# A change to a kernel

A Trainium2 kernel in raw Bass. Each change is traced through the code before it is run; then its result is given, and at the end why.

## The inputs

From the reference program:

~~~python
D_MODEL = 1024
BATCH = 1
SEQ = 512
DEPTH = 2
GRID_W = 64
CTX_LEN = 256
EPS = 1e-6
ROPE_BASE = 10000.0
HEAD_DIM = 64
SWA_HEADS = 6
SWA_KV_HEADS = 2
SWA_WINDOW = 128
SWA_BLOCK = 128
GDN_HEADS = 6
GDN_DK = 64
GDN_DV = 64
GDN_CONV = 5
GDN_CHUNK = 64
MLA_HEADS = 4
MLA_Q_RANK = 192
MLA_KV_RANK = 128
MLA_NOPE = 64
MLA_ROPE = 32
MLA_V = 64
MLA_BLOCK = 128
D_MIX = SWA_HEADS * HEAD_DIM + GDN_HEADS * GDN_DV + MLA_HEADS * MLA_V
GDN_QKV = 2 * GDN_HEADS * GDN_DK + GDN_HEADS * GDN_DV
PROJ_SPLITS = (SWA_HEADS * HEAD_DIM, SWA_KV_HEADS * HEAD_DIM, SWA_KV_HEADS * HEAD_DIM,
               GDN_QKV, GDN_HEADS * GDN_DV, 4 * GDN_HEADS,
               MLA_Q_RANK, MLA_KV_RANK, MLA_ROPE)
D_PROJ = sum(PROJ_SPLITS)
N_EXPERTS = 64
MOE_TOP_K = 8
MOE_GROUPS = 8
MOE_TOPK_GROUPS = 4
D_EXPERT = 256
D_SHARED = 256
ROUTED_SCALE = 2.5
MOE_BLOCK = 128
kernel_name = "hybrid_dit_hymba_swa_gdn_mla_moe"
~~~

The reference program's inputs, by name, type and shape:

~~~text
x: float32 [1, 512, 1024]
c: float32 [1, 1024]
ctx: float32 [1, 256, 1024]
c_ctx: float32 [1024]
ada_w: float32 [2, 1024, 6144]
ada_b: float32 [2, 6144]
mix_norm_pre: float32 [2, 1024]
mix_norm_post: float32 [2, 1024]
ffn_norm_pre: float32 [2, 1024]
ffn_norm_post: float32 [2, 1024]
w_in: float32 [2, 1024, 2552]
w_out: float32 [2, 1024, 1024]
swa_sink: float32 [2, 6]
gdn_conv_w: float32 [2, 5, 1152]
gdn_a_log: float32 [2, 2, 6]
gdn_dt_bias: float32 [2, 2, 6]
gdn_norm_w: float32 [2, 64]
mla_q_norm: float32 [2, 192]
mla_w_uq: float32 [2, 192, 384]
mla_kv_norm: float32 [2, 128]
mla_w_ukv: float32 [2, 128, 512]
router_w: float32 [2, 1024, 64]
router_bias: float32 [2, 64]
expert_w_gate: float32 [2, 64, 1024, 256]
expert_w_up: float32 [2, 64, 1024, 256]
expert_w_down: float32 [2, 64, 256, 1024]
shared_w_gate: float32 [2, 1024, 256]
shared_w_up: float32 [2, 1024, 256]
shared_w_down: float32 [2, 256, 1024]
~~~

## The kernel

This version passes the check below. Parts that the changes do not touch are left out, as marked.

~~~python
import numpy as np
import concourse.bass as bass
from concourse import mybir
from contextlib import ExitStack
F32 = mybir.dt.float32
I32 = mybir.dt.int32
ACT = mybir.ActivationFunctionType
ALU = mybir.AluOpType
AX = mybir.AxisListType
P = 128
D = 1024
DK = D // P
NLAYER = 2
SEQ, CTXN = 512, 256
NLT, NT = SEQ // P, (SEQ + CTXN) // P
NTOK = NT * P
EPS = 1e-6
GRID_W = 64
SWA_H, SWA_KV, HD = 6, 2, 64
GH = 6
MH, MNOPE, MROPE = 4, 64, 32
# ... lines 22 to 27 left out
W_VB = SWA_KV * HD + 4 * GH
# ... lines 29 to 31 left out
GCH = 3 * GH * HD
# ... lines 33 to 45 left out
def shape_constants():
    parts, at = {}, {}
# ... lines 48 to 68 left out
    def rope(dim):
        half = dim // 2
# ... lines 71 to 89 left out
        at[k] = (n, n + v.shape[1])
# ... lines 91 to 96 left out
def small_layout():
    at, n = {}, 0
    for k, w in COLS + ROWS:
        at[k] = (n, n + w)
        n += w
    return at, n
class Chain:
    def __init__(self, eng, sem):
        self.eng, self.sem, self.n = eng, sem, 0
    def __call__(self, ins):
        ins.then_inc(self.sem, 1)
        self.n += 1
        self.eng.wait_ge(self.sem, self.n)
# ... lines 110 to 119 left out
class Arena:
    def __init__(self, tensor, words):
        self.tensor, self.words, self.used = tensor, words, []
    def take(self, stack, name, shape, dt=F32, place=None):
        n = int(np.prod(shape[1:]))
        n += n % 2
        if place is None:
            at = 0
            for a, b in sorted(self.used):
                if a - at >= n:
                    break
                at = max(at, b)
        else:
            at = place
# ... lines 134 to 145 left out
ARENA_WORDS = 53200
# ... lines 147 to 151 left out
def build(nc, A, out):
# ... lines 153 to 163 left out
    with outer:
        arena = Arena(outer.enter_context(nc.sbuf_tensor("arena", [P, ARENA_WORDS], F32)), ARENA_WORDS)
        sbuf = arena.take
        psum = outer.enter_context(nc.psum_tensor("psum", [P, 8, 512], F32))
# ... lines 168 to 173 left out
        def cst(name, a=0, b=None):
            lo, hi = C_AT[name]
            return const[:, lo + a:(lo + b if b is not None else hi)]
        def par(l, name, a=0, b=None):
            lo, hi = S_AT[name]
            return small[:, l, lo + a:(lo + b if b is not None else hi)]
# ... lines 180 to 259 left out
        def make_rows(l, tag, kinds, rows):
            st, S = ExitStack(), Sems(nc, f"rows{tag}{l}")
            n_items = 2 * len(kinds)
            with st:
                col = sbuf(st, "col", [P, len(kinds), 2, DK])
                diag = sbuf(st, "diag", [P, 2, D])
                step, diag_ready, bcast, copied = S("step"), S("diag_ready"), S("bcast"), S("copied")
                with nc.Block() as block:
                    @block.vector
                    def _(dve):
                        ch = Chain(dve, step)
                        for j, (slot, gain, plus) in enumerate(kinds):
                            src = mod[:, l, slot * DK:(slot + 1) * DK, :].rearrange("p k s -> p s k")
# ... lines 273 to 304 left out
        def carve(block):
            at = [0]
# ... lines 307 to 319 left out
        def phase_front(l, nq, vb, featroom, lateroom, X):
# ... lines 321 to 323 left out
            feat, gqT, gkT = early(NT, GCH), early(3, NTOK), early(3, NTOK)
            sqT, skT, mqT, mkT, mv = late(3, NTOK), late(NTOK), late(MH, NTOK), late(MH, NTOK), late(NT, MH, HD)
# ... lines 326 to 336 left out
            with st:
# ... lines 338 to 361 left out
                sq_done, ms_done, rstd, step, h_ready, turned, cols_ready, lo_ready, hi_ready = (
# ... lines 363 to 366 left out
                prod, out_done, set_up, astep = S("prod"), S("out_done"), S("set_up"), S("astep")
# ... lines 368 to 377 left out
                with nc.Block() as block:
# ... lines 379 to 428 left out
                    def _(act):
# ... lines 430 to 434 left out
                        def evict_chan(j, s):
# ... lines 436 to 439 left out
                            nc.scalar.copy(chan[:, j, a:a + w], bank(n, w)).then_inc(out_done, 1)
# ... lines 441 to 445 left out
                        def take_feat(j):
                            act.wait_ge(ch_turned, j + 1)
                            b = 2 * (j % 2)
                            flat = psum[:, b:b + 2, :].rearrange("p b n -> p (b n)")[:, 0:NTOK]
                            nc.scalar.copy(feat[:, :, j * P:(j + 1) * P], flat.rearrange("p (i n) -> p i n", n=P)).then_inc(feat_ready, 1)
                        def evict_tok(i, c):
# ... lines 452 to 454 left out
                            if c == 0:
# ... lines 456 to 460 left out
                                nc.scalar.copy(p_[:, O_CKV:W_PATT], ps[:, W_VB + SWA_KV * HD:]).then_inc(out_done, 1)
# ... lines 462 to 466 left out
                            else:
                                nc.scalar.activation(z_[:, Z_A:], ps[:, 0:GH * HD - Z_A], ACT.Silu).then_inc(z_ready, 1)
                                nc.scalar.copy(p_[:, O_CQ:O_CKV], ps[:, GH * HD - Z_A:]).then_inc(out_done, 1)
                        def square_unit(i):
                            if i >= 2:
                                act.wait_ge(fss_done, i - 1)
                            nc.scalar.activation(sqf[:, i % 2], feat[:, i, 0:NQK], ACT.Square).then_inc(fsq_done, 1)
                        def take_unit(i):
                            act.wait_ge(u_turned, i + 1)
                            b = 2 * (i % 2)
                            flat = psum[:, b:b + 2, :].rearrange("p b n -> p (b n)")
                            nc.scalar.copy(gqT[:, :, i * P:(i + 1) * P], flat[:, 0:384].rearrange("p (m n) -> p m n", n=P))
                            nc.scalar.copy(gkT[:, :, i * P:(i + 1) * P], flat[:, 384:768].rearrange("p (m n) -> p m n", n=P)).then_inc(u_out, 1)
# ... lines 480 to 487 left out
                        def take_latent(i):
# ... lines 489 to 496 left out
                            nc.scalar.copy(skT[:, sl], psum[:, 0, 3 * P:4 * P]).then_inc(copied1, 1)
                        def take_heads(i):
# ... lines 499 to 502 left out
                            nc.scalar.copy(mkT[0:MQ, :, sl], psum[0:MQ, 1, :].rearrange("p (m n) -> p m n", n=P)).then_inc(copied2, 1)
# ... lines 504 to 548 left out
                    def _(dve):
# ... lines 550 to 597 left out
                        for i in range(NT):
# ... lines 599 to 601 left out
                            nc.vector.tensor_tensor(v, v, nrm[:, i].unsqueeze(2).to_broadcast([P, 12, HD]), ALU.mult).then_inc(unit_done, 1)
# ... lines 603 to 615 left out
                        for i in range(NT):
# ... lines 617 to 638 left out
                            nc.vector.scalar_tensor_tensor(out=cn[:, QR:QR + KVR], in0=p_[:, O_CKV:O_KR], scalar=ss[:, i, 1:2],
                                                           in1=par(l, "kv_norm"), op0=ALU.mult, op1=ALU.mult).then_inc(cn_done, 1)
# ... lines 641 to 656 left out
                            nc.vector.tensor_copy(km[:, :, MNOPE:MQ], kr[:, :].unsqueeze(1).to_broadcast([P, MH, MROPE])).then_inc(qk_done, 1)
                            dve.wait_ge(qk_done, i + 1)
                    @block.tensor
                    def _(pe):
# ... lines 661 to 768 left out
                        turn_latent(NT - 1)
                        up(NT - 1)
# ... lines 771 to 777 stand in the diff
                    swa = h < SWA_H
                    if i >= NLT:
# ... lines 780 to 785 left out
            NU = len(units)
            blocks = [(0, b) for b in range(4, 12)] + [(1, b) for b in range(4)] if l == 0 else [(1, b) for b in range(4, 12)]
            EVERY = NU // len(blocks)
            OUT, MOD = 6, 7
            st, S = ExitStack(), Sems(nc, f"at{l}")
            with st:
# ... lines 792 to 794 left out
                nb = sbuf(st, "nb", [P, 2])
                es = sbuf(st, "es", [P, 4, 2])
                den = sbuf(st, "den", [P, 4])
# ... lines 798 to 803 stand in the diff
                cat_out = S("cat_out")
                step, scored, nb_done, exp_done, turned, et_done, pv_done, out_done = (
                    S("step"), S("scored"), S("nb_done"), S("exp_done"), S("turned"), S("et_done"), S("pv_done"), S("out_done"))
# ... lines 807 to 809 left out
                with nc.Block() as block:
                    @block.sync
                    def _(sp):
# ... lines 813 to 816 left out
                        for h in range(SWA_H + MH):
                            sp.wait_ge(out_done, (h + 1) * nq)
                            a = h * HD if h < SWA_H else (SWA_H + GH + h - SWA_H) * HD
                            sp.dma_start(cat_dram[0:nq * P, a:a + HD].rearrange("(i p) n -> p i n", p=P), cat[:, :, a:a + HD]).then_inc(cat_out, 16)
                        sp.wait_ge(cat_out, 16 * (SWA_H + MH))
                    @block.tensor
                    def _(pe):
                        def score(u):
# ... lines 825 to 827 left out
                            if swa:
                                g, j = h // 3, h % 3
                                q, k = sqT[:, j, i * P:(i + 1) * P], kz[:, g]
                            else:
                                q, k = mqT[0:MQ, h - SWA_H, i * P:(i + 1) * P], mkT[0:MQ, h - SWA_H, :]
# ... lines 833 to 842 left out
                        def values(u):
# ... lines 844 to 847 left out
                            for c, kt in enumerate(keys):
                                v = vb[:, kt, (h // 3) * HD:(h // 3 + 1) * HD] if swa else mv[:, kt, h - SWA_H, :]
                                last = nc.tensor.matmul(psum[:, OUT, (u % 2) * HD:(u % 2 + 1) * HD], ET[:, u % 2, c * P:(c + 1) * P], v,
                                                        start=(c == 0), stop=(c == len(keys) - 1))
                            last.then_inc(pv_done, 1)
                        def product(n):
                            pe.wait_ge(wa_in[n % 2], 16 * (n // 2) + 16)
                            if n:
                                pe.wait_ge(mod_stored, n)
                            else:
                                pe.wait_ge(mod_zeroed, 1)
                            mod_product(wa[:, n % 2], MOD).then_inc(mod_prod, 1)
# ... lines 860 to 865 stand in the diff
                            n, at = u // EVERY, u % EVERY
                            if u + 1 < NU:
                                score(u + 1)
                            if n < len(blocks) and at == 1:
                                product(n)
                            if n < len(blocks) and at == 3:
                                turn_row(n)
# ... lines 873 to 878 stand in the diff
                        ch = Chain(dve, step)
                        def bias(u):
# ... lines 881 to 892 left out
                            m, o = mx[:, u % 2:u % 2 + 1], nb[:, u % 2:u % 2 + 1]
                            if swa:
                                ch(nc.vector.tensor_scalar(m, m, HD ** -0.5, par(l, "sink", h, h + 1), ALU.mult, ALU.max))
# ... lines 896 to 904 left out
                        def write(u):
                            h, i = units[u][0:2]
                            c = h * HD if h < SWA_H else (SWA_H + GH + h - SWA_H) * HD
                            dve.wait_ge(pv_done, u + 1)
# ... lines 909 to 916 stand in the diff
                            if n < len(blocks) and at == 4:
                                dve.wait_ge(mod_turned, n + 1)
                                mod_store(*blocks[n], MOD).then_inc(mod_stored, 1)
                            bias(u)
                            if u >= 2:
# ... lines 922 to 927 stand in the diff
                        write(NU - 1)
                    @block.scalar
                    def _(act):
                        def exps(u):
# ... lines 932 to 936 left out
                            bias = nb[:, u % 2:u % 2 + 1]
                            if swa:
                                nc.scalar.activation(es[:, u % 4, 1:2], par(l, "sink", h, h + 1), ACT.Exp, bias=bias)
# ... lines 940 to 947 stand in the diff
                            n = len(units[u][4]) * P
                            act.wait_ge(turned, u + 1)
                            if u >= 2:
                                act.wait_ge(pv_done, u - 1)
                            nc.scalar.copy(ET[:, u % 2, 0:n], tflat[:, 0:n]).then_inc(et_done, 1)
                            m = u // EVERY
                            if m < len(blocks) and u % EVERY == 1:
                                act.wait_ge(mod_prod, m + 1)
# ... lines 956 to 984 stand in the diff
                masked, dt1_done, u_prod, wt_prod, u_copied, wt_copied = (
                    S("masked"), S("dt1_done"), S("u_prod"), S("wt_prod"), S("u_copied"), S("wt_copied"))
                x_prod, x_done, dt_prod, dt_done, tr_done, d_done = [
                    [S(f"{name}{c}") for c in range(4)] for name in ("x_prod", "x_done", "dt_prod", "dt_done", "tr_done", "d_done")]
                half = lambda r: slice(64 * r, 64 * r + 64)
                chain = lambda G, d: 2 * (G % 2) + d
                nth = lambda G, v: LAST * (G // 2) + v
                blk = lambda q, m: slice((3 * q + m) * CHUNK, (3 * q + m + 1) * CHUNK)
# ... lines 993 to 999 stand in the diff
                    for a in range(3):
                        live = [(G, a + 1)] if G < NT else []
                        if G and a < 2:
                            live.append((G - 1, a + 4))
                        slots.append((G, a, live))
# ... lines 1005 to 1023 stand in the diff
                                nc.scalar.activation(KO[:, H, d], psum[:, d, 0:GW], ACT.Exp).then_inc(exp_done, 1)
                        def take_q(H):
                            for d in range(2):
                                act.wait_ge(q_turned, 2 * H + d + 1)
                                nc.scalar.copy(QT[:, H, d], psum[:, d, 0:GW]).then_inc(q_copied, 1)
                        def take_inverse(G, v):
                            for d in range(2):
                                c = chain(G, d)
                                act.wait_ge(tr_done[c], nth(G, v) + 1)
                                nc.scalar.copy(U[:, G, d], psum[:, 4 + c, 0:GW]).then_inc(d_done[c], 1)
                        def tail(G):
                            for d in range(2):
                                act.wait_ge(u_prod, 2 * G + d + 1)
                                nc.scalar.copy(U[:, G, d], psum[:, 4 + chain(G, d), 0:GW]).then_inc(u_copied, 1)
                            act.wait_ge(wt_prod, 2 * G + 2)
                            for d in range(2):
                                nc.scalar.copy(WT[:, G, d].rearrange("p (m r c) -> p r m c", r=2, c=CHUNK),
# ... lines 1041 to 1056 left out
                    def _(pool):
# ... lines 1058 to 1063 left out
                        wide = lambda ap: ap.unsqueeze(1).unsqueeze(1).to_broadcast([P, 2, 3, CHUNK])
                        def exponents(H):
                            for d in range(2):
                                nc.gpsimd.tensor_tensor(qmn(KO[:, H, d]), wide(cst("reach", d * CHUNK, (d + 1) * CHUNK)),
                                                        per_head(g, H, d), ALU.mult).then_inc(trig_done, 1)
                                nc.gpsimd.tensor_tensor(qmn(U[:, H, d]), wide(cst("beyond", d * CHUNK, (d + 1) * CHUNK)),
                                                        per_head(nb, H, d), ALU.add).then_inc(trig_done, 1)
                        def queries(H):
                            for d in range(2):
                                scaled(QT[:, H, d], feat[:, H, 0:GH * HD], eg, H, d).then_inc(qe_done, 1)
                        def first_level(H):
                            for d in range(2):
# ... lines 1076 to 1080 left out
                                nc.gpsimd.tensor_tensor(v6(DT[:, H % 3, d]), v6(WT[:, H, d]), b6(cst("level", lo, lo + CHUNK)), ALU.mult).then_inc(masked, 1)
                                pool.wait_ge(masked, n + 1)
                                nc.gpsimd.tensor_tensor(v6(DT[:, H % 3, d]), b6(cst("unit")), v6(DT[:, H % 3, d]), ALU.subtract).then_inc(dt1_done, 1)
                        def keys(H):
                            for d in range(2):
                                n = 2 * H + d
                                if H >= 2:
                                    pool.wait_ge(wt_prod, n - 3)
# ... lines 1089 to 1098 stand in the diff
                            if H + 1 < NT:
                                exponents(H + 1)
                                queries(H + 1)
# ... lines 1102 to 1118 stand in the diff
                                if H:
                                    pe.wait_ge(q_copied, 2 * (H - 1) + d + 1)
                                nc.tensor.matmul(psum[:, d, 0:GW], cst("chunk"), KO[:, H, d], start=True, stop=False)
                                nc.tensor.matmul(psum[:, d, 0:GW], cst("ident"), U[:, H, d], start=False, stop=True).then_inc(rowed, 1)
                        def products(H):
# ... lines 1124 to 1127 left out
                            for f, other in ((0, gkT), (1, gqT)):
                                for m in range(3):
                                    for q in range(2):
                                        for r in range(2):
                                            sl = slice(H * P + 64 * r, H * P + 64 * r + 64)
                                            last = nc.tensor.matmul(psum[half(r), 2 + q, (3 * f + m) * CHUNK:(3 * f + m + 1) * CHUNK],
                                                                    gkT[half(q), m, sl], other[half(q), m, sl], start=True, stop=True)
                            last.then_inc(kk_done, 1)
                        def turn_q(H):
                            for d in range(2):
# ... lines 1138 to 1140 left out
                                for k in range(3):
                                    last = nc.tensor.transpose(psum[:, d, k * P:(k + 1) * P], QT[:, H, d, k * P:(k + 1) * P], cst("ident"))
# ... lines 1143 to 1175 left out
                        def solve(G):
                            pe.wait_ge(it_done, 2 * min(G + 3, NT))
                            for d in range(2):
# ... lines 1179 to 1187 left out
                                for m, q in heads:
                                    h = 2 * m + q
                                    for r in range(2):
                                        last = nc.tensor.matmul(psum[half(q), 2 + r, 192 * d + m * HD:192 * d + (m + 1) * HD],
                                                                kg[half(r), G % 2, d, h * HD:(h + 1) * HD], DT[half(r), G % 3, d, blk(q, m)], start=True, stop=True)
# ... lines 1193 to 1197 left out
                        for G, a, live in slots:
# ... lines 1199 to 1212 left out
                                if v < LAST:
                                    turn_inverse(T, v)
                            if a == 2 and G + 1 < NT:
# ... lines 1216 to 1237 stand in the diff
                                dve.wait_ge(exp_done, 2 * H + d + 1)
                                nc.vector.tensor_tensor(two(WT[:, H, d]), psum[:, 2:4, 0:192], two(KO[:, H, d]), ALU.mult).then_inc(lt_done, 1)
                                nc.vector.tensor_tensor(two(IT[:, H, d]), psum[:, 2:4, 192:384], two(KO[:, H, d]), ALU.mult).then_inc(it_done, 1)
# ... lines 1241 to 1246 left out
                        def update(G, v):
                            for d in range(2):
                                c = chain(G, d)
                                dve.wait_ge(dt_prod[c], nth(G, v - 1) + 1)
                                nc.vector.tensor_tensor(DT[:, G % 3, d], DT[:, G % 3, d], psum[:, 4 + c, 0:GW], ALU.subtract).then_inc(dt_done[c], 1)
# ... lines 1252 to 1266 left out
        def phase_gdn_scan(l, nq, U, WT, QT, IT, KO, gS, ob, wo, ct, sz, w_in, c_in):
# ... lines 1268 to 1271 left out
            half = lambda r: slice(64 * r, 64 * r + 64)
# ... lines 1273 to 1277 left out
            with st:
# ... lines 1279 to 1287 left out
                with nc.Block() as block:
# ... lines 1289 to 1295 left out
                    def _(pool):
                        nc.gpsimd.memset(state[:, :, :], 0.0).then_inc(zeroed, 1)
                        nc.gpsimd.memset(decayed[:, :, :], 0.0).then_inc(zeroed, 1)
                        for t in range(NSTEP):
                            if t:
                                for d in range(2):
                                    pool.wait_ge(s_done, 2 * (t - 1) + d + 1)
                                    i, r = orders[d][t] // 2, orders[d][t] % 2
                                    nc.gpsimd.tensor_tensor(decayed[:, d].rearrange("p (m e) -> p m e", e=HD),
                                                            state[:, d].rearrange("p (m e) -> p m e", e=HD),
                                                            gS[:, i, r, d].unsqueeze(2).to_broadcast([P, 3, HD]), ALU.mult).then_inc(dec_done, 1)
                            if t and wanted[t - 1] and second_visit(t - 1):
                                pool.wait_ge(dec_done, 2 * t)
                                pool.wait_ge(o_copied, 2 * n_out[t])
                                for d in range(2):
                                    i, r = orders[d][t - 1] // 2, orders[d][t - 1] % 2
                                    nc.gpsimd.tensor_tensor(ob[half(r), i], ob[half(r), i], late[half(r), t % 2], ALU.add).then_inc(added, 1)
# ... lines 1313 to 1315 left out
                        for d in range(2):
                            i, r = orders[d][NSTEP - 1] // 2, orders[d][NSTEP - 1] % 2
                            nc.gpsimd.tensor_tensor(ob[half(r), i], ob[half(r), i], late[half(r), NSTEP % 2], ALU.add).then_inc(added, 1)
                    @block.tensor
                    def _(pe):
                        pe.wait_ge(zeroed, 2)
                        for t in range(NSTEP):
                            at = [(d, orders[d][t] // 2, orders[d][t] % 2) for d in range(2)]
# ... lines 1324 to 1359 left out
                    def _(dve):
                        dve.wait_ge(zeroed, 2)
                        for t in range(NSTEP):
                            at = [(d, orders[d][t] // 2, orders[d][t] % 2) for d in range(2)]
                            for d, i, r in at:
# ... lines 1365 to 1367 left out
                                nc.vector.tensor_tensor(hq(vn[half(r), :]), hq(U[half(r), i, d]), me(psum[half(r), 0:2, 0:3 * HD]), ALU.subtract).then_inc(vn_done, 1)
# ... lines 1369 to 1374 left out
                    def _(act):
                        for t in range(NSTEP):
# ... lines 1377 to 1381 left out
                            for d in range(2):
                                i, r = orders[d][t] // 2, orders[d][t] % 2
                                dst = late[half(r), (t + 1) % 2] if second_visit(t) else ob[half(r), i]
                                nc.scalar.copy(hq(dst), psum[half(r), 2 + 2 * d:4 + 2 * d, :].rearrange("p q (m n) -> p q m n", n=P)[:, :, 0:3, 0:HD]).then_inc(o_copied, 1)
# ... lines 1386 to 1393 left out
        def phase_tail(l, nq, ob, W, dest, wk, idx, plan, route_keep, xg, gathered, xT, xT_ready, sz, w_in, c_in, T):
# ... lines 1395 to 1405 left out
            with st:
# ... lines 1407 to 1454 left out
                turned_c, hT_ready, lg_prod, score_done, step, mh_set = (
# ... lines 1456 to 1464 left out
                with nc.Block() as block:
# ... lines 1466 to 1524 left out
                    def _(act):
# ... lines 1526 to 1530 left out
                        def take_cat(i):
# ... lines 1532 to 1534 left out
                            nc.scalar.copy(two(cT[:, i % 2]), psum[:, 0:2, :]).then_inc(cT_ready, 1)
# ... lines 1536 to 1544 left out
                        def take_h(i):
                            act.wait_ge(turned_c, i + 1)
                            act.dma_start(h2_dram[i * P:(i + 1) * P, :], hh[:, i % 2]).then_inc(h_out[i % 2], 16)
                            nc.scalar.copy(two(hT[:, i]), psum[:, 6:8, :]).then_inc(hT_ready, 1)
# ... lines 1549 to 1551 left out
                        def gate_shared(t):
# ... lines 1553 to 1556 left out
                            nc.scalar.copy(su_[:, t % 2], psum[:, 2 + t % 2, DE:2 * DE]).then_inc(up_done, 1)
                        def take_hidden(t):
# ... lines 1559 to 1561 left out
                            nc.scalar.copy(hTe[:, t % 2], psum[:, 7, 0:DE]).then_inc(hTe_ready, 1)
                        def take_shared(t):
# ... lines 1564 to 1569 left out
                            nc.scalar.copy(two(yb[:, r]), psum[:, 4:6, :]).then_inc(yb_ready, 1)
# ... lines 1571 to 1575 left out
                        def take_row(n):
                            j, s = spreads[n]
                            act.wait_ge(spread_done, n + 1)
                            nc.scalar.copy(two(rows[:, j, s]), psum[:, 4 + 2 * (n % 2):6 + 2 * (n % 2), :]).then_inc(row_copied, 1)
# ... lines 1580 to 1682 left out
                                last = nc.tensor.matmul(psum[:, 0, i * NE:(i + 1) * NE], cst("before") if j == i else cst("ones"), M[:, j],
                                                        start=(j == 0), stop=(j == i))
# ... lines 1685 to 1758 left out
                    def _(dve):
# ... lines 1760 to 1763 left out
                        def gate(i):
# ... lines 1765 to 1791 left out
                        def choose(i):
# ... lines 1793 to 1805 left out
                            flat = lambda ap: ap.rearrange("p a b -> p (a b)")
# ... lines 1807 to 1827 left out
                        for j, (slot, gain, plus) in enumerate(kinds):
                            src = mod[:, l, slot * DK:(slot + 1) * DK, :].rearrange("p k s -> p s k")
# ... lines 1830 to 1881 left out
                        for i in range(nq):
# ... lines 1883 to 1886 left out
                            V.tensor_tensor(bo[i % 2], cst("iota")[:, 0:NB].unsqueeze(1).to_broadcast([P, TOPK, NB]),
                                            b8[:, i].unsqueeze(2).to_broadcast([P, TOPK, NB]), ALU.is_equal).then_inc(same_ready, 1)
# ... lines 1889 to 1906 left out
        def phase_experts(l, nq, W, idx, plan, xs, ys, wk, route_keep, xg, gathered, xT, xT_ready):
# ... lines 1908 to 1910 left out
            with st:
# ... lines 1912 to 1917 left out
                step = S("step")
# ... lines 1919 to 1926 left out
                with nc.Block() as block:
# ... lines 1928 to 2014 left out
                    def _(act):
                        def take_x(r):
                            nc.scalar.copy(xT[:, r].rearrange("p (b n) -> p b n", b=2), psum[:, 0:2, :]).then_inc(xT_ready, 1)
# ... lines 2018 to 2022 left out
                        with act.Fori(0, NB // 2) as i:
                            with act.If(pairs > i):
# ... lines 2025 to 2030 left out
                                for r in range(2):
# ... lines 2032 to 2034 left out
                                    nc.scalar.copy(yb[:, r, 0:512], psum[:, LEFT[r], :]).then_inc(ys_ready, 1)
# ... lines 2036 to 2038 left out
                        for r in range(2):
                            act.wait_ge(y_out[r], 16 * pairs + 16)
                            nc.scalar.copy(sg[:, r, 0:2], yb[:, r, 0:2]).then_inc(stores_done, 1)
# ... lines 2042 to 2071 left out
        def phase_combine(l, nq, dest, wk, xs, ys):
# ... lines 2073 to 2077 left out
            with st:
# ... lines 2079 to 2089 left out
                step, used, summed, left_squared, right_squared, ms_done, rs_done, x_ready, mh_set = (
# ... lines 2091 to 2093 left out
                with nc.Block() as block:
# ... lines 2095 to 2123 left out
                    def _(act):
# ... lines 2125 to 2132 left out
                        for s in range(NS):
                            act.wait_ge(spread, s + 1)
                            nc.scalar.copy(rows[:, s].rearrange("p (c n) -> p c n", c=2), psum[:, 4 + 2 * s:6 + 2 * s, :]).then_inc(rows_ready, 1)
# ... lines 2136 to 2163 left out
                    def _(dve):
# ... lines 2165 to 2167 left out
                        for s in range(NS):
                            nc.vector.tensor_tensor(diag[:, s].rearrange("p (k c) -> p k c", c=P),
                                                    cst("ident").unsqueeze(1).to_broadcast([P, DK, P]),
                                                    col[:, s].unsqueeze(2).to_broadcast([P, DK, P]), ALU.mult).then_inc(diag_ready, 1)
# ... lines 2172 to 2205 left out
        def mixer(l, nq, outer_st):
            keep, feats, att = ExitStack(), ExitStack(), ExitStack()
            with keep:
                gS = sbuf(keep, "gS", [P, NT, 2, 2, 3])
                w0 = max(b for a, b in arena.used) + NT * GH * HD
                with feats:
                    featroom = sbuf(feats, "featroom", [P, NT * GCH + 6 * NTOK])
# ... lines 2213 to 2215 left out
                        phase_modulation(front_rows(featroom)[0], x_in)
                    vb = sbuf(feats, "vb", [P, NT, W_VB])
                    with att:
# ... lines 2219 to 2229 stand in the diff
                W = arena.tensor[0:P, w0:w0 + WRING * WSLOT]
                T = Sems(nc, f"ta{l}")
                w_in, c_in = T("w_in"), [T("c_in0"), T("c_in1")]
                wo, rows, cT, ct = merge_room(W)
                phase_gdn_scan(l, nq, U, WT, QT, IT, KO, gS, ob, wo, ct, sz, w_in, c_in)
            sbuf(outer_st, "W_high", [P, WSLOT], place=last)
# ... lines 2236 to 2266 left out
def kernel(**inputs):
# ... lines 2268 to 2271 left out
    I = {k: _np.asarray(v) for k, v in inputs.items()}
# ... lines 2273 to 2289 left out
    gate = _np.concatenate([I["shared_w_gate"][:, None], I["expert_w_gate"]], 1)
# ... lines 2291 to 2314 left out
~~~

## The check

Each version is built for the chip and then run in the instruction-level simulator with its race detector on. The run must end, and the outputs must be finite and agree with the reference within bounds. A version can fail by a data race, a semaphore race, a deadlock, NaN or inf, wrong values, a read of memory that it has not written, or a refusal by the build. The simulator fills memory that was never written with NaN and refuses most reads of bytes that still belong to an earlier tile.

## Change 1, to the kernel above

~~~diff
--- before.py
+++ after.py
@@ -771,7 +771,12 @@
                         turn_heads(NT - 1)
                 S.end()
             return feat, gqT, gkT, sqT, skT, mqT, mkT, mv
-        def phase_attention(l, nq, vb, sqT, skT, mqT, mkT, mv, cat):
+        def phase_attention(l, nq, vb, sqT, skT, mqT, mkT, mv, cat, gates_of, gS):
+            g, nbg, eg, ek = gates_of
+            H2 = 2 * GH
+            B0 = SWA_KV * HD
+            GATE = 2 * HD
+            SUM, ALL, HALF = GATE, GATE + NT * H2, GATE + 2 * NT * H2
             units = []
             for h in range(SWA_H + MH):
                 for i in range(nq):
@@ -798,6 +803,12 @@
                 kz = sbuf(st, "kz", [P, SWA_KV, NTOK])
                 wa = sbuf(st, "wa", [P, 2, DK, 512])
                 row = sbuf(st, "row", [P, 512])
+                sp_ = sbuf(st, "softplus", [P, NT, 2 * H2])
+                tmp = sbuf(st, "softtmp", [P, NT, 2 * H2])
+                na = sbuf(st, "na", [P, H2])
+                gc = sbuf(st, "gc", [P, NT, H2])
+                gstep, gastep, g_ready, sums, gc_ready, eg_ready = (
+                    S("gstep"), S("gastep"), S("g_ready"), S("sums"), S("gc_ready"), S("eg_ready"))
                 kz_ready = S("kz_ready")
                 wa_in, mod_zeroed, mod_prod, row_ready, mod_turned, mod_stored = (
                     [S("wa_in0"), S("wa_in1")], S("mod_zeroed"), S("mod_prod"), S("row_ready"), S("mod_turned"), S("mod_stored"))
@@ -860,6 +871,17 @@
                         def turn_row(n):
                             pe.wait_ge(row_ready, n + 1)
                             mod_turn(row, MOD).then_inc(mod_turned, 1)
+                        def gate_sums():
+                            pe.wait_ge(g_ready, 1)
+                            gv = g.rearrange("p i h -> p (i h)")
+                            for d in range(2):
+                                nc.tensor.matmul(psum[:, OUT, SUM + d * NT * GH:SUM + (d + 1) * NT * GH], cst("tri", d * P, (d + 1) * P),
+                                                 g[:, :, d * GH:(d + 1) * GH], start=True, stop=True)
+                            nc.tensor.matmul(psum[:, OUT, ALL:HALF], cst("chunk"), gv, start=True, stop=True)
+                            for r in range(2):
+                                last = nc.tensor.matmul(psum[:, OUT, HALF + r * NT * H2:HALF + (r + 1) * NT * H2],
+                                                        cst("half", r * P, (r + 1) * P), gv, start=True, stop=True)
+                            last.then_inc(sums, 1)
                         pe.wait_ge(kz_ready, 2 * SWA_KV)
                         score(0)
                         for u in range(NU):
@@ -873,6 +895,8 @@
                             if u:
                                 values(u - 1)
                             turn(u)
+                            if u == 8:
+                                gate_sums()
                         values(NU - 1)
                     @block.vector
                     def _(dve):
@@ -909,8 +933,28 @@
                             nc.vector.tensor_scalar(cat[:, i, c:c + HD], psum[:, OUT, (u % 2) * HD:(u % 2 + 1) * HD], den[:, u % 4:u % 4 + 1], None,
                                                     ALU.mult).then_inc(out_done, 1)
                             dve.wait_ge(out_done, u + 1)
-                        for g in range(SWA_KV):
-                            nc.vector.memset(kz[64 - 64 * g:128 - 64 * g, g], 0.0).then_inc(kz_ready, 1)
+                        gch = Chain(dve, gstep)
+                        def soft_args():
+                            gch(nc.vector.tensor_scalar(sp_[:, :, 0:H2], vb[:, :, B0:B0 + H2], -1.0, None, ALU.mult))
+                            gch(nc.vector.tensor_tensor(sp_[:, :, H2:2 * H2], vb[:, :, B0 + H2:B0 + 2 * H2],
+                                                        par(l, "dt_bias").unsqueeze(1).to_broadcast([P, NT, H2]), ALU.add))
+                        def log_gates():
+                            dve.wait_ge(gastep, 4)
+                            gch(nc.vector.scalar_tensor_tensor(out=sp_[:, :, :], in0=sp_[:, :, :], scalar=0.0, in1=tmp[:, :, :], op0=ALU.max, op1=ALU.add))
+                            nc.vector.scalar_tensor_tensor(out=g, in0=sp_[:, :, H2:2 * H2], scalar=-1.0,
+                                                           in1=na[:, :].unsqueeze(1).to_broadcast([P, NT, H2]),
+                                                           op0=ALU.mult, op1=ALU.mult).then_inc(g_ready, 1)
+                        def exponents_of():
+                            dve.wait_ge(sums, 1)
+                            for d in range(2):
+                                gch(nc.vector.tensor_copy(gc[:, :, d * GH:(d + 1) * GH],
+                                                          psum[:, OUT, SUM + d * NT * GH:SUM + (d + 1) * NT * GH].rearrange("p (i h) -> p i h", h=GH)))
+                            gch(nc.vector.scalar_tensor_tensor(out=nbg, in0=sp_[:, :, 0:H2], scalar=-1.0, in1=gc[:, :, :],
+                                                               op0=ALU.mult, op1=ALU.subtract))
+                            nc.vector.tensor_tensor(ek, psum[:, OUT, ALL:HALF].rearrange("p (i h) -> p i h", h=H2), nbg,
+                                                    ALU.add).then_inc(gc_ready, 1)
+                        for g_ in range(SWA_KV):
+                            nc.vector.memset(kz[64 - 64 * g_:128 - 64 * g_, g_], 0.0).then_inc(kz_ready, 1)
                         nc.vector.memset(psum[:, MOD, :], 0.0).then_inc(mod_zeroed, 1)
                         for u in range(NU):
                             n, at = u // EVERY, u % EVERY
@@ -922,6 +966,12 @@
                                 write(u - 2)
                             if u >= 1:
                                 norm(u - 1)
+                            if u == 1:
+                                soft_args()
+                            if u == 7:
+                                log_gates()
+                            if u == 10:
+                                exponents_of()
                         if NU >= 2:
                             write(NU - 2)
                         norm(NU - 1)
@@ -940,8 +990,24 @@
                             nc.scalar.activation(E[:, u % 2, 0:b - a], sflat(u)[:, a:b], ACT.Exp, bias=bias,
                                                  scale=HD ** -0.5 if swa else MQ ** -0.5,
                                                  accum_out=es[:, u % 4, 0:1]).then_inc(exp_done, 1)
-                        for g in range(SWA_KV):
-                            nc.scalar.copy(kz[64 * g:64 * g + 64, g], skT[64 * g:64 * g + 64, :]).then_inc(kz_ready, 1)
+                        gch = Chain(act, gastep)
+                        def soft_logs():
+                            gch(nc.scalar.activation(na[:, :], par(l, "a_log"), ACT.Exp))
+                            act.wait_ge(gstep, 2)
+                            gch(nc.scalar.activation(tmp[:, :, :], sp_[:, :, :], ACT.Abs))
+                            gch(nc.scalar.activation(tmp[:, :, :], tmp[:, :, :], ACT.Exp, scale=-1.0))
+                            gch(nc.scalar.activation(tmp[:, :, :], tmp[:, :, :], ACT.Ln, bias=1.0))
+                        def gate_exps():
+                            act.wait_ge(gc_ready, 1)
+                            nc.scalar.activation(eg, gc[:, :, :], ACT.Exp).then_inc(eg_ready, 1)
+                            nc.scalar.activation(ek, ek, ACT.Exp).then_inc(eg_ready, 1)
+                            for r in range(2):
+                                for q in range(2):
+                                    src = psum[64 * q:64 * q + 64, OUT, HALF + r * NT * H2:HALF + (r + 1) * NT * H2].rearrange(
+                                        "p (i d m q) -> p i d m q", d=2, m=3, q=2)
+                                    nc.scalar.activation(gS[64 * q:64 * q + 64, :, r], src[:, :, :, :, q], ACT.Exp).then_inc(eg_ready, 1)
+                        for g_ in range(SWA_KV):
+                            nc.scalar.copy(kz[64 * g_:64 * g_ + 64, g_], skT[64 * g_:64 * g_ + 64, :]).then_inc(kz_ready, 1)
                         for u in range(min(2, NU)):
                             exps(u)
                         for u in range(NU):
@@ -956,29 +1022,23 @@
                                 if m:
                                     act.wait_ge(mod_turned, m)
                                 nc.scalar.copy(row[:, :], psum[:, MOD, :]).then_inc(row_ready, 1)
+                            if u == 4:
+                                soft_logs()
+                            if u == 11:
+                                gate_exps()
                             if u + 2 < NU:
                                 exps(u + 2)
+                        act.wait_ge(eg_ready, 6)
                 S.end()
-        def phase_gdn_prepare(l, vb, feat, gqT, gkT, U, WT, QT, IT, KO, gS):
+        def phase_gdn_prepare(l, feat, gqT, gkT, U, WT, QT, IT, KO, gates_of):
             st, S = ExitStack(), Sems(nc, f"gp{l}")
-            H2 = 2 * GH
-            B0 = SWA_KV * HD
+            g, nb, eg, ek = gates_of[0:4]
             GW = GH * CHUNK
             LAST = NLEV - 1
             with st:
                 X = sbuf(st, "Xl", [P, 4, GW])
                 DT = sbuf(st, "DT", [P, 3, 2, GW])
                 kg = sbuf(st, "kg", [P, 2, 2, GW])
-                sp_ = sbuf(st, "softplus", [P, NT, 2 * H2])
-                tmp = sbuf(st, "softtmp", [P, NT, 2 * H2])
-                g = sbuf(st, "g", [P, NT, H2])
-                na = sbuf(st, "na", [P, H2])
-                gc = sbuf(st, "gc", [P, NT, H2])
-                nb = sbuf(st, "nbg", [P, NT, H2])
-                eg = sbuf(st, "eg", [P, NT, H2])
-                ek = sbuf(st, "ek", [P, NT, H2])
-                step, astep, g_ready, sums, gc_ready, eg_ready = (
-                    S("step"), S("astep"), S("g_ready"), S("sums"), S("gc_ready"), S("eg_ready"))
                 trig_done, rowed, exp_done, kk_done, lt_done, it_done, qe_done, q_turned, q_copied, ko_done, kg_done = (
                     S("trig_done"), S("rowed"), S("exp_done"), S("kk_done"), S("lt_done"), S("it_done"), S("qe_done"),
                     S("q_turned"), S("q_copied"), S("ko_done"), S("kg_done"))
@@ -993,7 +1053,6 @@
                 v6 = lambda ap: ap.rearrange("p (b n) -> p b n", n=CHUNK)
                 b6 = lambda ap: ap.unsqueeze(1).to_broadcast([P, GH, CHUNK])
                 two = lambda ap: ap.rearrange("p (q x) -> p q x", q=2)
-                flat = lambda ap: ap.rearrange("p i h -> p (i h)")
                 heads = [(m, q) for m in range(3) for q in range(2)]
                 slots = []
                 for G in range(NT + 1):
@@ -1005,19 +1064,6 @@
                 with nc.Block() as block:
                     @block.scalar
                     def _(act):
-                        ch = Chain(act, astep)
-                        ch(nc.scalar.activation(na[:, :], par(l, "a_log"), ACT.Exp))
-                        act.wait_ge(step, 2)
-                        ch(nc.scalar.activation(tmp[:, :, :], sp_[:, :, :], ACT.Abs))
-                        ch(nc.scalar.activation(tmp[:, :, :], tmp[:, :, :], ACT.Exp, scale=-1.0))
-                        ch(nc.scalar.activation(tmp[:, :, :], tmp[:, :, :], ACT.Ln, bias=1.0))
-                        act.wait_ge(gc_ready, 1)
-                        nc.scalar.activation(eg[:, :, :], gc[:, :, :], ACT.Exp).then_inc(eg_ready, 1)
-                        nc.scalar.activation(ek[:, :, :], ek[:, :, :], ACT.Exp).then_inc(eg_ready, 1)
-                        for r in range(2):
-                            for q in range(2):
-                                src = psum[64 * q:64 * q + 64, 2 + r, 0:NT * H2].rearrange("p (i d m q) -> p i d m q", d=2, m=3, q=2)
-                                nc.scalar.activation(gS[64 * q:64 * q + 64, :, r], src[:, :, :, :, q], ACT.Exp).then_inc(eg_ready, 1)
                         def gates(H):
                             for d in range(2):
                                 act.wait_ge(rowed, 2 * H + d + 1)
@@ -1089,10 +1135,7 @@
                                 scaled(kg[:, H % 2, d], feat[:, H, GH * HD:2 * GH * HD], eg, H, d).then_inc(kg_done, 1)
                                 pool.wait_ge(it_done, n + 1)
                                 scaled(KO[:, H, d], feat[:, H, GH * HD:2 * GH * HD], ek, H, d).then_inc(ko_done, 1)
-                        pool.wait_ge(g_ready, 1)
-                        pool.wait_ge(gc_ready, 1)
                         exponents(0)
-                        pool.wait_ge(eg_ready, 2)
                         queries(0)
                         for H in range(NT):
                             first_level(H)
@@ -1102,17 +1145,6 @@
                             keys(H)
                     @block.tensor
                     def _(pe):
-                        pe.wait_ge(g_ready, 1)
-                        gv = flat(g[:, :, :])
-                        for d in range(2):
-                            nc.tensor.matmul(psum[:, d, 0:NT * GH], cst("tri", d * P, (d + 1) * P),
-                                             g[:, :, d * GH:(d + 1) * GH], start=True, stop=True)
-                        nc.tensor.matmul(psum[:, 4, 0:NT * H2], cst("chunk"), gv, start=True, stop=True)
-                        for r in range(2):
-                            last = nc.tensor.matmul(psum[:, 2 + r, 0:NT * H2], cst("half", r * P, (r + 1) * P), gv, start=True, stop=True)
-                        last.then_inc(sums, 1)
-                        pe.wait_ge(gc_ready, 1)
-                        pe.wait_ge(eg_ready, 6)
                         def gate_rows(H):
                             for d in range(2):
                                 pe.wait_ge(trig_done, 2 * (2 * H + d + 1))
@@ -1216,22 +1248,6 @@
                                 turn_inverse(G + 1, 0)
                     @block.vector
                     def _(dve):
-                        ch = Chain(dve, step)
-                        ch(nc.vector.tensor_scalar(sp_[:, :, 0:H2], vb[:, :, B0:B0 + H2], -1.0, None, ALU.mult))
-                        ch(nc.vector.tensor_tensor(sp_[:, :, H2:2 * H2], vb[:, :, B0 + H2:B0 + 2 * H2],
-                                                   par(l, "dt_bias").unsqueeze(1).to_broadcast([P, NT, H2]), ALU.add))
-                        dve.wait_ge(astep, 4)
-                        ch(nc.vector.scalar_tensor_tensor(out=sp_[:, :, :], in0=sp_[:, :, :], scalar=0.0, in1=tmp[:, :, :], op0=ALU.max, op1=ALU.add))
-                        nc.vector.scalar_tensor_tensor(out=g[:, :, :], in0=sp_[:, :, H2:2 * H2], scalar=-1.0,
-                                                       in1=na[:, :].unsqueeze(1).to_broadcast([P, NT, H2]),
-                                                       op0=ALU.mult, op1=ALU.mult).then_inc(g_ready, 1)
-                        dve.wait_ge(sums, 1)
-                        for d in range(2):
-                            ch(nc.vector.tensor_copy(gc[:, :, d * GH:(d + 1) * GH], psum[:, d, 0:NT * GH].rearrange("p (i h) -> p i h", h=GH)))
-                        ch(nc.vector.scalar_tensor_tensor(out=nb[:, :, :], in0=sp_[:, :, 0:H2], scalar=-1.0, in1=gc[:, :, :],
-                                                          op0=ALU.mult, op1=ALU.subtract))
-                        nc.vector.tensor_tensor(ek[:, :, :], psum[:, 4, 0:NT * H2].rearrange("p (i h) -> p i h", h=H2), nb[:, :, :],
-                                                ALU.add).then_inc(gc_ready, 1)
                         def gated(H):
                             dve.wait_ge(kk_done, H + 1)
                             for d in range(2):
@@ -2219,11 +2235,13 @@
                         lateroom = sbuf(att, "lateroom", [P, (4 + 2 * MH) * NTOK + NT * MH * HD])
                         feat, gqT, gkT, sqT, skT, mqT, mkT, mv = phase_front(l, nq, vb, featroom, lateroom, X)
                         cat = sbuf(att, "cat", [P, nq, D])
-                        phase_attention(l, nq, vb, sqT, skT, mqT, mkT, mv, cat)
+                        at = ARENA_WORDS - 4 * NT * 2 * GH
+                        gates_of = [sbuf(feats, f"gate{k}", [P, NT, 2 * GH], place=at + k * NT * 2 * GH) for k in range(4)]
+                        phase_attention(l, nq, vb, sqT, skT, mqT, mkT, mv, cat, gates_of, gS)
                     last = w0 + (WRING - 1) * WSLOT
                     room = carve(sbuf(keep, "scanroom", [P, 10 * NT * GH * HD], place=last))
                     U, WT, QT, IT, KO = [room(NT, 2, GH * HD) for _ in range(5)]
-                    phase_gdn_prepare(l, vb, feat, gqT, gkT, U, WT, QT, IT, KO, gS)
+                    phase_gdn_prepare(l, feat, gqT, gkT, U, WT, QT, IT, KO, gates_of)
                 ob = sbuf(outer_st, "ob", [P, NT, GH * HD])
                 sbuf(outer_st, "W_low", [P, (WRING - 1) * WSLOT], place=w0)
                 sz = sbuf(outer_st, "sz", [P, 2, GH * HD])
~~~

### Trace

1. The hunks in order.
- Attention header: takes `gates_of, gS`. Unpacks `g, nbg, eg, ek`. Sets `H2`=12, `B0`=128, `GATE`=128 and `SUM, ALL, HALF`.
- Attention buffers: adds `sp_`, `tmp`, `na`, `gc`, and six semaphores `gstep … eg_ready`.
- Attention PE: `gate_sums()` writes bank `OUT`=6, called after `turn(8)`.
- Attention DVE: `soft_args` at u=1, `log_gates` at 7, `exponents_of` at 10. The memset loop variable becomes `g_`.
- Attention ACT: `soft_logs` at u=4, `gate_exps` at 11, final `act.wait_ge(eg_ready, 6)`. The copy loop variable becomes `g_`.
- `phase_gdn_prepare`: loses its gate buffers, six semaphores, `flat`, and the gate blocks and waits of ACT, Pool, PE and DVE.
- `mixer`: four gate tiles placed at the arena top, and both calls changed.

2. Column arithmetic in bank 6. NT*H2 = 72 and NT*GH = 36. SUM covers 128:164 and 164:200. ALL = 200 gives 200:272. HALF = 128+144 = 272 gives 272:344 and 344:416. The end is 416, below 512. `values` writes columns 0:128 only, through `(u % 2) * HD`. Every gate matmul stays inside one bank. The shapes match the old ones: 36 columns from `g[:, :, d * GH:(d + 1) * GH]`, 72 from `gv`.

3. Can a start flag damage a partial sum? The Trainium skill's PSUM page says a first matmul clears the bits of the whole bank in the quadrants written, not the data. `gate_sums` follows `values(7)`, whose group ends with `stop=(c == len(keys) - 1)`, and precedes `values(8)`. No group is open in bank 6 then. The gate matmuls are single-instruction groups on disjoint columns, so none must accumulate. `values(8)` later clears bits but leaves columns 128:416 intact. Closed by the PE program order.

4. Are bytes of bank 6 shared without order? DVE reads SUM and ALL after `dve.wait_ge(sums, 1)`, carried by the last gate matmul; matmuls complete in order. ACT reads HALF after `act.wait_ge(gc_ready, 1)`, and DVE raised that after waiting on `sums`. Nothing writes 128:416 again in this phase. By bytes there is no race.

5. By bank there is a question. DVE `write(7)` at u=9 reads 64:128 once `pv_done` is 8. PE may be in `gate_sums` meanwhile, since `score(9)`, which `bias(9)` presumably needs, was issued earlier. At u=11 ACT reads HALF while PE may run `values(11)`. The Trainium skill says that different engines in one bank and quadrant at once collide on the chip even at disjoint columns. So on silicon this is a real exposure. Whether the old `values(u)` overlapped `write(u-1)` in the same bank rests on lines 844 to 847, which are left out. The two 64-column halves would serve little if those waits kept the two apart. The point stays open as the main risk, not proven as a failure in the simulator.

6. Semaphore counts. DVE `gch`: `soft_args` raises `gstep` to 2, `log_gates` to 3, `exponents_of` to 4, 5, 6. ACT waits `gstep` 2 after its first chained exp. ACT `gch` raises `gastep` to 1 (na), 2, 3, 4. DVE waits 4. `g_ready`, `sums` and `gc_ready` each get one increment. `eg_ready` gets 2 from `eg`, `ek` and 4 from the `gS` loops, so 6. Each semaphore has a single incrementing engine.

7. Progress by hand.
- ACT at u=4 needs `turned` 5, then `gstep` 2, given at DVE u=1. `soft_logs` needs nothing more. `exps(6)` follows it.
- DVE at u=7: `norm(6)` presumably needs the exp of unit 6, issued by ACT at u=4 after `soft_logs`. Then `gastep` 4 is met.
- PE at u=8 waits `g_ready` after `turn(8)`. DVE reaches it at u=7, needing scores through 7 and `write(5)`, whose `values(5)` runs at PE u=6. No cycle.
- DVE at u=10 waits `sums`. `bias(10)` needs `score(10)`, issued at PE u=9, after the sums.
- ACT at u=11 needs `turned` 12. The `row` copy (m=2, remainder 1) needs `mod_prod` 3, from PE `product(2)` at u=11, which waits `mod_stored` 2, from DVE u=9. Then `gc_ready` comes from DVE u=10, which does not need ACT u=11. `exps(13)` follows.
- Last trips: ten heads give NU = 60 for nq=6, or 40 for nq=4, so u=11 always occurs. The closing wait on 6 is satisfied.

8. DVE hazards between neighbours. A same-engine read after write needs a semaphore by the Trainium skill. `sp_` is updated by a chained op before `g` reads it. `na` and `tmp` are covered by `gastep` 4. Both `gc` copies are chained before `nbg`. `nbg` is chained before the op that adds it into `ek`. That op has one PSUM input. On ACT, `tmp` goes through three chained activations. The unchained `eg`, `ek` and four `gS` operations write disjoint bytes and read nothing made by each other.

9. Names. `g` is now an outer local. `score` assigns its own `g, j = h // 3, h % 3` locally. The old `for g in range(SWA_KV)` would have made `g` local to the DVE body and broken `log_gates`; it is renamed `g_`. `nbg` does not hide attention's `nb` tile. `g` passed bare to `out=` and `g.rearrange` needs an AP. All arena tiles are pieces of one tensor, and `carve(sbuf(...))` and `gkT` style uses fit that, though the return line of `take` is left out. Unit building at 780 to 785 is left out too.

10. Do the inputs exist? `vb` is filled by `phase_front` before attention, with gate columns at 128:152 (`W_VB = SWA_KV * HD + 4 * GH`). All 64-partition halves of `gS` are written: q picks the half, r the slot, matching the deleted code.

11. Removed waits in prepare. Pool starts `exponents(0)` with `g` and `nb`, and `queries(0)` with `eg`; ACT, DVE and PE finished these in the previous Block, ending with `act.wait_ge(eg_ready, 6)`. PE's `gate_rows(0)` waits on `trig_done`, so the two removed PSUM guards only protected reads that no longer exist there. `per_head(g, ...)`, `eg` and `ek` come from `gates_of[0:4]` in matching order. No printed line still uses `flat`, `H2`, `B0` or `step`; the left-out lines cannot be checked.

12. Space. Gate tiles take 4*72 = 288 words from 52912 to 53200 exactly. Attention gains 144+144+12+72 = 372 words besides. Prepare loses 144+144+12+5*72 = 660 and carries the 288 top words. Lifetime: the tiles sit on `feats`, live through prepare and freed before the scan. `scanroom` spans 23040 words from `last`; its base depends on left-out `WRING` and `WSLOT`, so overlap with 52912 cannot be summed. The growth of 660 words (2640 bytes) in attention is small.

13. Weighing. Dataflow, counts and progress all close. Ranked remaining risks: bank 6 shared at disjoint columns (possible B, depending on how coarse the detector is), then arena room (H). The riskiest new access is ACT's read of HALF while PE continues `values`. Its bytes are ordered by `act.wait_ge(gc_ready, 1)` and untouched by later matmuls, which stay in 0:128. The forecast is a pass.

Verdict before the run: it passes the check (chance of passing: 76 in 100).

### Result

The version failed with a data race.

~~~text
PsumBankConflict: PSUM bank conflict (core 0): DVE READ(psum) and the earlier PE WRITE(psum) both use PSUM bank 6, partitions 0-31, and nothing orders them: the earlier instruction is PE instruction #696 and engine DVE is only synchronized with PE instructions through #686.
Prior Instruction I-1986 :  PE Matmult out=[dt.float32@psum_set+3416:[[4096, 128], [1, 72]]] in=[dt.float32@arena_set+52912:[[53200, 128], [1, 72]], dt.float32@arena_set+768:[[53200, 128], [1, 128]]] start_tensor_calc=True stop_tensor_calc=True tile_size=(128, 128) tile_position=(0, 0)  update:S[at0_sums]++1
Current Instruction I-3016 : DVE TensorScalarPtr wait:S[at0_pv_done]>=8 out=[dt.float32@arena_set+29988:[[53200, 128], [1, 64]]] in=[dt.float32@psum_set+3136:[[4096, 128], [1, 64]], dt.float32@arena_set+38133:[[53200, 128], [1, 1]]] op0=AluOpType.mult reverse0=False op1=AluOpType.bypass reverse1=False apply_transpose=False is_tensor_scalar_addr=False is_scalar_tensor_tensor=False is_tensor_tensor_scan=False negate_second_output=False  update:S[at0_out_done]++1
~~~

## Trying a fix

Step 5 found this: DVE's read at 3136 is `write(7)`, released by `at0_pv_done` 8; PE #696, at 3416, is `gate_sums`' last matmul. DVE knows PE only through #686. The sums need `out_done` 8 first, and both gate readers must finish before `values(9)` and `write(9)` reuse bank 6.

~~~diff
--- before.py
+++ after.py
@@ -873,4 +873,5 @@
                             mod_turn(row, MOD).then_inc(mod_turned, 1)
                         def gate_sums():
+                            pe.wait_ge(out_done, 8)
                             pe.wait_ge(g_ready, 1)
                             gv = g.rearrange("p i h -> p (i h)")
@@ -894,4 +895,6 @@
                                 turn_row(n)
                             if u:
+                                if u == 10:
+                                    pe.wait_ge(eg_ready, 6)
                                 values(u - 1)
                             turn(u)
@@ -1025,5 +1028,5 @@
                             if u == 4:
                                 soft_logs()
-                            if u == 11:
+                            if u == 9:
                                 gate_exps()
                             if u + 2 < NU:
~~~

`write(7)` now precedes the sums; `values(9)`, and through `pv_done` also `write(9)`, follow both gate readers. The new risk is a cycle. `gate_exps` at ACT 9 needs DVE 10, which needs `score(10)`, `values(8)` and exponentials through unit 9, all issued earlier. PE 10 issues `score(11)` before its wait. Left-out waits likely fit this, and `values(8)` likely already follows `write(7)`. No space is added. A pass is likely. Chance of passing: 86 in 100.

The patched version passed the check.

The pass confirms that the bank is ordered and that the units still progress in both layers, as the try had called likely from left-out waits. No run tested the `eg_ready` wait or the move of `gate_exps()` to u=9 alone, and the patched version was not run on a chip. The printed lines do show that the wait at PE u=10 needs the move: ACT at u=11 first waits for `turned` 12, which PE raises at u=11, so PE and ACT would wait for each other. The patch cures the fault and gives up `values(9)` overlapping the gate readers.

## Why change 1 failed

The rule that decides comes from the message and the Trainium skill's PSUM page: two engines must not use one bank and 32-partition quadrant unordered, even at disjoint columns. Before the change the gate sums ran in the Block of `phase_gdn_prepare`, where no attention drain exists, and PE waited for `gc_ready` 1 and `eg_ready` 6 before its next work. On a chip, the skill says, colliding reads mostly return wrong data and raise `PSUM_COLLISION`.

The trace in hindsight. Step 5 had the pair and the bank rule, but left it open because of the lines left out of `values`. Those lines cannot order it: `write(7)` waits for `pv_done` 8, which `values(7)` itself raises, and `values(8)` comes after the gate matmuls on PE. The printed `pe.wait_ge(g_ready, 1)` is met at DVE u=7, so it does not hold the sums back for `write(7)` at u=9. The waits of `turn(8)` are left out, but the message says that nothing orders the pair.

Step 4 is true of bytes alone. Step 13 goes wrong in letting ordered bytes carry its forecast of a pass: `act.wait_ge(gc_ready, 1)` orders the HALF bytes, not the bank. It also ranks ACT's read of HALF as the riskiest access, while the pair that failed is DVE's `write(7)` and the sums.

The second exposure in step 5, ACT reading HALF beside `values(11)`, is likely a real second fault that no run showed: ACT raises `et_done` 12 before `gate_exps()`, so a wait on it would not hold `values(11)` back. Step 5 missed three likely pairs of the same kind: DVE's reads in `exponents_of()` at u=10 beside `values(9)`, and ACT's read of HALF beside DVE's reads in `write(10)` and in `write(11)`. No printed wait orders any of them. The patched version closes them all by letting `values(9)` wait for `eg_ready` 6.

To carry over. When a change places new matmul outputs in spare columns of a PSUM bank that another engine is still draining, check order per bank and quadrant in both directions: the latest matmul covered by each reader's wait, and the latest read covered by the matmul's wait. Reads by two different engines in one bank and quadrant need an order too.
